# A change to a kernel

A Trainium2 kernel in Tile for eight cores. Each change is traced through the code before it is run; then its result is given, and at the end why.

## The inputs

From the reference program:

~~~python
D_MODEL = 2048
BATCH = 1
SEQ = 256
DEPTH = 1
D_INNER_A = 3 * D_MODEL // 2
HEAD_DIM_A = 64
N_HEADS_A = D_INNER_A // HEAD_DIM_A
N_GROUPS_A = 8
HEADS_PER_GROUP = N_HEADS_A // N_GROUPS_A
D_STATE_A = 128
CONV_A = 4
CHUNK = 256
CONV_DIM_A = D_INNER_A + 2 * N_GROUPS_A * D_STATE_A
D_S5 = D_MODEL // 2
S5_GROUP = 16
N_GROUPS_S5 = D_S5 // S5_GROUP
S5_STATE = 64
D_FF = 256 * ((8 * D_MODEL // 3 + 255) // 256)
CONV_FFN = 3
EPS = 1e-6
DT_MIN = 1e-3
DT_MAX = 1e-1
EIG_MAX = -1e-4
IN_COLS = D_INNER_A + CONV_DIM_A + N_HEADS_A + D_S5 + 2 * D_MODEL
kernel_name = "hybrid_ssd_s5_gated_convffn"
~~~

The reference program's inputs, by name, type and shape, before any split over the cores:

~~~text
x: bfloat16 [1, 256, 2048]
norm_mix_w: bfloat16 [1, 2048]
w_in: bfloat16 [1, 2048, 13360]
conv_a_w: bfloat16 [1, 4, 5120]
conv_a_b: bfloat16 [1, 5120]
dt_bias: bfloat16 [1, 48]
a_log: bfloat16 [1, 48]
d_a: bfloat16 [1, 48]
norm_a_w: bfloat16 [1, 3072]
w_proj_a: bfloat16 [1, 3072, 2048]
s5_lam_re: bfloat16 [1, 64, 64]
s5_lam_im: bfloat16 [1, 64, 64]
s5_log_dt: bfloat16 [1, 64]
s5_b_re: bfloat16 [1, 64, 64, 16]
s5_b_im: bfloat16 [1, 64, 64, 16]
s5_c_re: bfloat16 [1, 64, 16, 64]
s5_c_im: bfloat16 [1, 64, 16, 64]
s5_d: bfloat16 [1, 1024]
w_s5_glu: bfloat16 [1, 1024, 4096]
w_out: bfloat16 [1, 2048, 2048]
norm_ffn_w: bfloat16 [1, 2048]
w_up: bfloat16 [1, 2048, 11264]
conv_ffn_w: bfloat16 [1, 3, 11264]
conv_ffn_b: bfloat16 [1, 11264]
w_down: bfloat16 [1, 5632, 2048]
norm_final_w: bfloat16 [2048]
~~~

## The kernel

This version passes the check below. Parts that the changes do not touch are left out, as marked.

~~~python
import math
from contextlib import ExitStack
import concourse.bass as bass
from concourse import mybir
from concourse.libnrt import PhysicalAddress, get_dma_mask_from_physical, logical_to_physical_core_id
AX = ("core_a", "core_b", "hbm")
BF = mybir.dt.bfloat16
F32 = mybir.dt.float32
F32R = mybir.dt.float32r
OP = mybir.AluOpType
AF = mybir.ActivationFunctionType
GROUPS = [list(range(8))]
EPS = 1e-6
MAGIC = 12582912.0
TWO_PI = 6.283185
def input_shard_spec():
    return {
        "w_proj_a": (None, None, AX),
        "w_out": (None, None, AX),
        "w_down": (None, AX, None),
        "s5_lam_re": (None, AX, None),
        "s5_lam_im": (None, AX, None),
# ... lines 23 to 34 left out
def kernel(tc, ins, outs, dbg=None):
    nc = tc.nc
    V, S, G, T, SP = nc.vector, nc.scalar, nc.gpsimd, nc.tensor, nc.sync
    dbg = dbg or (lambda name, ap: None)
    ET = mybir.EngineType
    pid = SP.partition_id()
    def after(dma, *insts):
        for i in insts:
            tc.add_manual_dep(
                dma.ins,
                i.ins.name,
                mybir.DependencyInfo(mybir.DependencyClass.Sync, mybir.DependencyReason.DATA),
                reason="paced load",
            )
    with ExitStack() as st:
# ... lines 50 to 53 left out
        def mmt(shape, name):
            return pp.tile(shape, F32, name=name, tag="mm", bufs=4)
        def auxt(shape, name, dt=F32):
            return pp.tile(shape, dt, name=name, tag="aux", bufs=2)
        def trt(shape, name, dt=BF):
            return pp.tile(shape, dt, name=name, tag="tr", bufs=2)
        def small(shape, name, dt=BF):
            return cp.tile(shape, dt, name=name)
        x_ext = ins["x"][0].rearrange("(t p) d -> p t d", p=128)
        x_sb = [wp.tile([128, 2048], BF, name=f"x_sb{t}", tag=f"hall{t}") for t in range(2)]
# ... lines 64 to 70 left out
        loads = []
        def paced(out, in_, depth=2):
            d = SP.dma_start(out=out, in_=in_)
            if depth and len(loads) >= depth:
                after(d, loads[-depth])
            loads.append(d)
            return d
        def load_cols(name, base, n, tags, depth=0):
            step = 16 // len(tags)
            ts = []
            for i, tag in enumerate(tags):
                t = wp.tile([128, step, n], BF, name=f"{name}{i}", tag=tag)
                paced(t[:], w_in_v[:, i * step : (i + 1) * step, bass.ds(pid * n + base, n)], depth)
                ts.append(t)
            return ts
        w_xs = [wp.tile([128, 8, 384], BF, name=f"w_xs{h}", tag=f"wup0{h}") for h in range(2)]
        for c in range(4):
            paced(w_xs[c // 2][:, 4 * (c % 2) : 4 * (c % 2) + 4], w_in_v[:, 4 * c : 4 * c + 4, bass.ds(pid * 384 + 3072, 384)], 0)
        w_ut = wp.tile([128, 16, 128], BF, name="w_u", tag="s5all")
        for i in range(2):
            paced(w_ut[:, 8 * i : 8 * i + 8], w_in_v[:, 8 * i : 8 * i + 8, bass.ds(pid * 128 + 8240, 128)], 0)
        w_dt = load_cols("w_dt", 8192, 6, ["w_dt"])[0]
        w_Bt = wp.tile([128, 16, 128], BF, name="w_B", tag="mall0")
        for i in range(2):
            paced(w_Bt[:, 8 * i : 8 * i + 8], w_in_v[:, 8 * i : 8 * i + 8, bass.ds(pid * 128 + 6144, 128)], 3)
        w_B = [w_Bt]
        w_C = load_cols("w_C", 7168, 128, ["mall1"], 3)
# ... lines 98 to 100 left out
        identf = cp.tile([128, 128], F32, name="identf")
        onesf = cp.tile([128, 128], F32, name="onesf")
        ident = cp.tile([128, 128], BF, name="ident")
        ones = cp.tile([128, 128], BF, name="ones")
        tri2 = cp.tile([128, 2, 128], BF, name="tri2")
        tri = tri2[:, 0]
        suf = cp.tile([128, 128], BF, name="suf")
        mneg = cp.tile([128, 3, 128], BF, name="mneg")
        blk = cp.tile([128, 128], F32, name="blk")
        e2 = cp.tile([2, 2, 64], BF, name="e2")
        tcol = cp.tile([128, 256], F32, name="tcol", tag="yg")
        pws = cp.tile([128, 4], F32, name="pws")
        bbd = cp.tile([128, 2, 4, 32], BF, name="bbd")
        parv = cp.tile([128, 4, 2, 16], F32, name="parv")
        raws = [cp.tile([128, 3 + 256], BF, name=f"raw{i}", tag=f"raw{i}") for i in range(5)]
# ... lines 116 to 125 left out
        zt = cp.tile([128, 256], BF, name="zt")
        V.memset(zt[:], 0.0)
        def warm(n):
            wps = pp.tile([128, 256], F32, name="warm", tag="mm", bufs=4)
            for _ in range(n):
                T.matmul(wps[:], lhsT=zt[:, 0:128], rhs=zt[:], start=True, stop=True)
        G.dma_start(out=ld2[:], in_=ins["s5_log_dt"][0].rearrange("(j g) -> g j", g=2), allow_slow_non_contiguous=True)
        G.affine_select(identf[:], onesf[:], pattern=[[-1, 128]], compare_op=OP.is_equal, fill=0.0, base=0, channel_multiplier=1)
        V.tensor_copy(ident[:], identf[:])
        G.dma_start(out=rowA[0:4], in_=ins["s5_lam_re"][0].rearrange("(j g) p -> j (g p)", g=2))
        G.dma_start(out=rowA[4:8], in_=ins["s5_lam_im"][0].rearrange("(j g) p -> j (g p)", g=2))
# ... lines 137 to 145 left out
        G.dma_start(out=dtb[:], in_=ins["dt_bias"][0].partition_broadcast(128))
        G.dma_start(out=alog[:], in_=ins["a_log"][0].partition_broadcast(128))
# ... lines 148 to 154 left out
        def rsqrt(out, sums, n, cols, name):
            ms = cp.tile([128, cols], F32, name=name + "_ms")
            V.tensor_scalar(ms[:], sums, 1.0 / n, EPS, OP.mult, OP.add)
            G.tensor_tensor(out, ms[:], pws[:, 0:cols], OP.pow)
        pcN = cp.tile([128, 16], F32, name="pcN")
# ... lines 160 to 165 left out
        def s4(name):
            return cp.tile([128, 4], F32, name="s5_" + name)
        xwT = [wp.tile([128, 8, 256], BF, name=f"xwT{i}", tag=f"part{i}") for i in range(2)]
        def xT(c):
# ... lines 170 to 174 left out
            if c < 3:
# ... lines 176 to 178 left out
                )
            else:
                for k in range(4):
                    S.activation(xwT[1][:, 4 + k, :], ps[:, k], AF.Copy, scale=nmT[:, 12 + k : 13 + k])
        ssx = cp.tile([128, 2, 2], F32, name="ssx")
        sq_junk = cp.tile([128, 1024], BF, name="sq_junk", tag="pa")
        def square(c, t):
            S.activation(sq_junk[:], x_sb[t][:, c * 1024 : c * 1024 + 1024], AF.Square, accum_out=ssx[:, t, c : c + 1])
        re, dts, davf = s4("re"), s4("dts"), cp.tile([128, 3], F32, name="davf")
        av, trn, rnd, thr = s4("a"), s4("trn"), s4("rnd"), s4("thr")
        rv, th2, sb, shb = s4("r"), s4("th2"), s4("sb"), s4("shb")
        expA = cp.tile([128, 6], F32, name="expA")
        q = cp.tile([128, 4, 256], F32, name="q", tag="q")
        qn = cp.tile([128, 4, 256], F32, name="qn", tag="yall1")
        fs = cp.tile([128, 4, 256], F32, name="fs", tag="fs")
# ... lines 194 to 203 left out
        pcA = cp.tile([128, 8], F32, name="pcA")
# ... lines 205 to 207 left out
        def xs_quarter(c):
            for j in range(3):
                for kt in range(4 * c, 4 * c + 4):
                    T.matmul(
                        xs_ps[j][:], lhsT=w_xs[kt // 8][:, kt % 8, 128 * j : 128 * j + 128], rhs=xwT[kt // 8][:, kt % 8, :],
                        start=(kt == 0), stop=(kt == 15),
                    )
# ... lines 215 to 221 left out
        ss1 = cp.tile([128, 2], F32, name="ss1")
        V.reduce_sum(ss1[:], ssx[:], axis=mybir.AxisListType.X)
        rs1 = cp.tile([128, 2], F32, name="rs1")
# ... lines 225 to 240 left out
        G.dma_start(out=da2[:, 0:3], in_=ins["d_a"][0].rearrange("(j g) -> g j", g=2), allow_slow_non_contiguous=True)
# ... lines 242 to 256 left out
        G.dma_start(out=rowB[0:1], in_=ins["s5_d"][0:1])
        G.dma_start(out=rowB[1:4], in_=ins["norm_a_w"][0].rearrange("(j p) -> j p", p=128))
        G.dma_start(out=rowB[4:6], in_=ins["norm_ffn_w"][0].rearrange("(j p) -> j p", p=128))
        V.tensor_tensor(t3[:], re[:], re[:], OP.mult)
        def row_bcast(col, n, name):
            dg = cp.tile([128, n, 128], F32, name=name + "_dg", tag="g3_")
            ps = auxt([128, n, 128], name + "_ps")
            for i in range(n):
                V.tensor_scalar(dg[:, i], identf[:], col[:, i : i + 1], None, OP.mult)
                T.matmul(ps[:, i], lhsT=onesf[:].bitcast(F32R), rhs=dg[:, i].bitcast(F32R), start=True, stop=True)
            return ps
        def inproj(w, c0, name, between=None):
            ps = mmt([128, 256], name)
            for kt in range(16):
                T.matmul(ps[:], lhsT=w[kt // (16 // len(w))][:, kt % (16 // len(w)), c0 : c0 + 128], rhs=xwT[kt // 8][:, kt % 8, :], start=(kt == 0), stop=(kt == 15))
                if between and kt in between:
                    between[kt]()
            return ps
        def half_in(ps, w, h):
            for kt in range(8 * h, 8 * h + 8):
                T.matmul(ps[:], lhsT=w[:, kt, :], rhs=xwT[h][:, kt % 8, :], start=(kt == 0), stop=(kt == 15))
        rsb1 = cp.tile([128, 2, 128], F32, name="rsb1")
# ... lines 279 to 292 left out
        def d6(name, dt=F32):
            return cp.tile([128, 2, 6], dt, name=name)
# ... lines 295 to 299 left out
        sinT = cp.tile([128, 4, 256], BF, name="sinT")
        cosT = cp.tile([128, 4, 256], BF, name="cosT")
# ... lines 302 to 323 left out
        u_bf = cp.tile([128, 256], BF, name="u_bf")
# ... lines 325 to 328 left out
        pr = [cp.tile([128, 4, 16], F32, name=f"bpr{i}") for i in range(4)]
# ... lines 330 to 333 left out
        for g2 in range(2):
            ph = slice(64 * g2, 64 * g2 + 64)
            cs = slice(16 * g2, 16 * g2 + 16)
            V.tensor_tensor(bbd[ph, 0, :, cs], pr[0][ph], pr[1][ph], OP.subtract)
            V.tensor_tensor(bbd[ph, 1, :, cs], pr[2][ph], pr[3][ph], OP.add)
        vrow = cp.tile([128, 6, 128], BF, name="vrow")
        D = cp.tile([128, 6, 2, 128], BF, name="D", tag="D")
        bu = wp.tile([128, 2, 4, 256], BF, name="bu", tag="rsv1")
        def bu_tile(j):
            ps = auxt([128, 2, 256], f"bu{j}")
            js = slice(32 * j, 32 * j + 32)
            for i in range(2):
                T.matmul(ps[:, i], lhsT=bT[js, i, :], rhs=u_bf[js, :], start=True, stop=True, tile_position=(32 * j, 0))
            S.activation(bu[:, :, j, :], ps[:], AF.Copy)
        cawb = cp.tile([128, 5, 4], BF, name="cawb")
        V.tensor_copy(cawb[:], psC[:, :, 0:4])
        caw = cp.tile([128, 5, 5], F32, name="caw")
        V.tensor_copy(caw[:], psC[:, :, 0:5])
        diag = wp.tile([128, 5, 4, 128], BF, name="diag", tag="rsv0")
# ... lines 353 to 364 left out
        def s5t(name, tag):
            return cp.tile([128, 4, 256], BF, name="s5_" + name, tag=tag)
        pa, pb, pc, pd = (s5t(n, n) for n in ("pa", "pb", "pc", "pd"))
        vr, vi = pa, pc
        def rotate(h):
            hs = slice(2 * h, 2 * h + 2)
            V.tensor_tensor(pa[:, hs], bu[:, 0, hs], cosT[:, hs], OP.mult)
            V.tensor_tensor(pb[:, hs], bu[:, 1, hs], sinT[:, hs], OP.mult)
            V.tensor_tensor(pc[:, hs], bu[:, 1, hs], cosT[:, hs], OP.mult)
            V.tensor_tensor(vr[:, hs], pa[:, hs], pb[:, hs], OP.add)
        par = cp.tile([128, 2], F32, name="par")
        pj = cp.tile([128, 128], F32, name="pj", tag="gth")
        bT = cp.tile([128, 2, 128], BF, name="bT")
# ... lines 378 to 396 left out
        ncol = cp.tile([128, 2, 6], F32, name="ncol")
        V.tensor_scalar(ncol[:], col_ps[:, 0:2], -1.0, None, OP.mult)
        usx = cp.tile([128, 6], F32, name="usx")
        S.activation(usx[:], col_ps[:, 2], AF.Exp)
        dtu = cp.tile([128, 6], F32, name="dtu")
        r2 = {}
        def decay(h):
            R = auxt([128, 2, 128], f"R{h}")
            T.matmul(R[:], lhsT=ident[:], rhs=mneg[:, 0:2], start=True, stop=False)
            for t in range(2):
                T.matmul(R[:, t], lhsT=dabf[:, t, h : h + 1].to_broadcast([128, 128]), rhs=tri, start=False, stop=(t == 1))
            if h % 4 == 0:
                r2[0] = trt([128, 4, 128], f"Rv{h}", F32)
            T.matmul(r2[0][:, h % 4], lhsT=dabf[:, 1, h : h + 1].to_broadcast([128, 128]), rhs=tri, start=True, stop=True)
            for t in range(2):
                S.activation(D[:, h, t], R[:, t], AF.Exp, bias=ncol[:, t, h : h + 1])
            if h in (3, 5):
                S.activation(vrow[:, 4 * (h // 4) : h + 1], r2[0][:, 0 : h % 4 + 1], AF.Exp)
        at = lambda f, i: (lambda: f(i))
        G.tensor_tensor(pd[:], bu[:, 0], sinT[:], OP.mult)
        cbd = cp.tile([128, 2, 2, 64], BF, name="cbd")
# ... lines 418 to 423 left out
        ps = inproj(w_C, 0, "C", {k: at(decay, n) for n, k in enumerate((0, 2, 5, 8, 11, 14))})
        wr, wi = bu[:, 0], bu[:, 1]
        def scan(w, v, j):
            V.tensor_tensor_scan(w[:, j], rv[:, j : j + 1].to_broadcast([128, 256]), v[:, j], 0.0, OP.mult, OP.add)
# ... lines 428 to 435 left out
        def zmix(j, ps):
            zr = cp.tile([128, 256], BF, name=f"zr{j}", tag="zr", bufs=2)
            V.tensor_tensor(zr[:], ps[:], rsb1f, OP.mult)
            zs = cp.tile([128, 256], BF, name=f"zs{j}")
            return lambda: S.activation(zs[:], zr[:], AF.Silu) and zs
        def conv(i, name):
            cps = mmt([128, 256], name + "_c")
            for j in range(4):
                T.matmul(cps[:], lhsT=diag[:, i, j, :], rhs=raws[i][:, j : j + 256], start=(j == 0), stop=(j == 3))
            o = cp.tile([128, 256], BF, name=name + "_s")
            S.activation(o[:], cps[:], AF.Silu, bias=caw[:, i, 4:5])
            dbg(name, o[:])
            return o
        def zmm(j, between=None):
            return inproj(w_z, 128 * j, f"z{j}", between)
        z0_ps = zmm(0)
        cT = cp.tile([128, 3, 128], BF, name="cT")
        ps = trt([128, 2, 128], "cT")
# ... lines 454 to 461 left out
        pcB = cp.tile([128, 6], F32, name="pcB")
# ... lines 463 to 475 left out
        cbs = cp.tile([128, 3, 128], BF, name="cbs")
# ... lines 477 to 482 left out
        Xdt = cp.tile([128, 2, 6, 64], BF, name="Xdt")
        Xu = cp.tile([128, 6, 64], BF, name="Xu")
        xt_ps = []
        def mk_xsT():
            for t in range(2):
                ps = trt([128, 6, 64], f"xsT{t}")
                for j in range(3):
                    T.transpose(ps[:, 2 * j : 2 * j + 2, :], xs[j][:, t * 128 : (t + 1) * 128], ident[:])
                xt_ps.append(ps)
        y5 = auxt([128, 256], "y5")
        def mk_y5():
            for n, (p, c) in enumerate(((p3, 2), (p2, 1), (p1, 0), (p4, 2))):
                for j in range(4):
                    js = slice(32 * j, 32 * j + 32)
                    T.matmul(y5[js, :], lhsT=cT[:, c, js], rhs=p[:, j], start=(n == 0), stop=(n == 3), tile_position=(0, 32 * j))
        z1_ps = zmm(1, {3: mk_xsT, 7: mk_y5})
        s5all = wp.tile([128, 8, 256], BF, name="s5all", tag="s5all")
        yall = [cp.tile([128, 8, 3, 128], BF, name=f"yall{t}", tag=f"yall{t}") for t in range(2)]
        class Exchange:
            def __init__(self, dsts):
                self.cm = tc.collective(replica_groups=GROUPS, shared_outs=list(dsts), sems=len(dsts))
                self.cc = self.cm.__enter__()
                self.n = 0
            def send(self, dst, src, **kw):
                sem = self.cc.sems[self.n]
                self.n += 1
                inc = self.cc.remote_dma_broadcast_einops(dst, src, remote_sem=sem, **kw)
                self.cc.wait_inc(sem, inc, acquire=[dst])
# ... lines 511 to 525 left out
            def close(self):
                self.cm.__exit__(None, None, None)
        mall = [wp.tile([128, 2, 8, 128], BF, name=f"mall{t}", tag=f"mall{t}") for t in range(2)]
        hall = [wp.tile([128, 8, 129], F32, name=f"hall{t}", tag=f"hall{t}") for t in range(2)]
        hres = [wp.tile([128, 256], BF, name=f"hres{t}", tag=f"hres{t}") for t in range(2)]
        rsvt = [wp.tile([128, 2048], BF, name=f"rsv{t}", tag=f"rsv{t}") for t in range(2)]
        PC = {(0, 0): (0, 0, 128), (0, 1): (0, 128, 128), (1, 0): (1, 0, 128), (1, 1): (1, 128, 96), (1, 2): (1, 224, 32)}
        rsv = {}
        for t, q in PC:
            _, f0_, w = PC[t, q]
            rsv[t, q] = rsvt[t][:, 8 * f0_ : 8 * (f0_ + w)].rearrange("p (c f) -> p c f", c=8)
        fl = [yall[t][:].rearrange("p a b c -> p (a b c)") for t in range(2)]
        fall0, fall1 = (fl[t][:, 0:2048].rearrange("p (r f) -> p r f", r=8) for t in range(2))
# ... lines 539 to 545 left out
        M = cp.tile([128, 6, 2, 128], BF, name="M", tag="q")
        Mv = cp.tile([128, 6, 128], BF, name="Mv", tag="fs")
        yg = cp.tile([128, 256], F32, name="yg", tag="yg")
        g2_, g3_, gth = (cp.tile([128, 256], F32, name=n, tag=n) for n in ("g2_", "g3_", "gth"))
        s5send = cp.tile([128, 256], BF, name="s5send")
        def mk_M(t):
            V.tensor_tensor(M[:, :, t], D[:, :, t], cbs[:, 2 * t].unsqueeze(1).to_broadcast([128, 6, 128]), OP.mult)
        def mk_X(t):
            V.tensor_tensor(Xdt[:, t], xt_ps[t][:], dtv[:, t].unsqueeze(2).to_broadcast([128, 6, 64]), OP.mult)
# ... lines 555 to 568 left out
        y3 = cp.tile([128, 3, 256], BF, name="y3")
        y3n = cp.tile([128, 3, 256], BF, name="y3n")
        ysqs, y2s = [], []
        def y_gate(j):
            V.tensor_tensor(y3[:, j], y2s[j][:], zs[j][:], OP.mult)
            ysq = cp.tile([128, 256], BF, name=f"ysq{j}", tag=f"raw{j}")
            S.activation(ysq[:], y3[:, j], AF.Square)
            ysqs.append(ysq)
        for j in range(3):
            yps = (mmt if j < 2 else auxt)([128, 256], f"yps{j}")
            for hh in range(2):
                h = 2 * j + hh
                hp = slice(64 * hh, 64 * hh + 64)
                T.matmul(yps[hp, 0:128], lhsT=Xdt[:, 0, h, :], rhs=M[:, h, 0, :], start=True, stop=True)
                T.matmul(yps[hp, 128:256], lhsT=Xdt[:, 1, h, :], rhs=M[:, h, 1, :], start=True, stop=False)
                T.matmul(yps[hp, 128:256], lhsT=Xu[:, h, :], rhs=Mv[:, h, :], start=False, stop=True)
            y2 = cp.tile([128, 256], BF, name=f"y2_{j}", tag="y2_", bufs=2)
            V.scalar_tensor_tensor(y2[:], xs[j][:], davf[:, j : j + 1], yps[:], OP.mult, OP.add)
            dbg(f"ssd{j}", y2[:])
            y2s.append(y2)
            if j:
                y_gate(j - 1)
            if j == 1:
                zs.append(zmix(2, z2_ps)())
        y_gate(2)
        V.scalar_tensor_tensor(s5send[:], gth[:], 1.0, yg[:], OP.add, OP.mult)
        ex.send(s5all[:], s5send[:], repeat="R p f -> S p R f")
        gates = [cp.tile([128, 2, 256], BF, name=f"gate{n}") for n in range(2)]
        sg_ = [cp.tile([128, 2, 256], BF, name=f"sg{n}_") for n in range(2)]
        def gate_mm(n, t, between=None):
            ps = mmt([128, 2, 128], f"g{n}{t}")
            w = (w_ga, w_gb)[n]
            for j in range(2):
                for kt in range(16):
                    if between and (j, kt) in between:
                        between[(j, kt)]()
                    T.matmul(
                        ps[:, j], lhsT=w[kt // 8][:, kt % 8, 128 * j : 128 * j + 128],
                        rhs=xwT[kt // 8][:, kt % 8, t * 128 : (t + 1) * 128], start=(kt == 0), stop=(kt == 15),
                    )
            return ps
        def gate_evict(n, t, ps):
            ts = slice(t * 128, (t + 1) * 128)
            gr = cp.tile([128, 2, 128], BF, name=f"g{n}{t}_r", tag="zr", bufs=2)
            op = V.tensor_tensor(gr[:], ps[:], rsb1[:, t : t + 1, :].to_broadcast([128, 2, 128]), OP.mult)
            S.activation(gates[n][:, :, ts], gr[:], AF.Tanh, scale=0.5)
            c = 0.125 if n else 0.5
            G.tensor_scalar(sg_[n][:, :, ts], gates[n][:, :, ts], c, c, OP.mult, OP.add)
            return op
        gp = gate_mm(0, 0)
        rsy = cp.tile([128, 2], F32, name="rsy")
        def y_sums():
            for t in range(2):
                for j in range(3):
                    T.matmul(ssy[:, t : t + 1], lhsT=ysqs[j][:, t * 128 : (t + 1) * 128], rhs=ones[:, 0:1], start=(j == 0), stop=(j == 2))
            rsqrt(rsy[:], ssy[:], 384, 2, "rsy")
        rsybs = []
        gp1 = gate_mm(1, 0, {(0, 4): y_sums, (1, 12): lambda: rsybs.append(row_bcast(rsy, 2, "rsyb"))})
        for j in range(3):
            S.activation(y3n[:, j], y3[:, j], AF.Copy, scale=pcB[:, 1 + j : 2 + j])
        gate_evict(0, 0, gp)
        gp = gp1
        rsyb = rsybs[0]
        for t in range(2):
            ysend = cp.tile([128, 3, 128], BF, name=f"ysend{t}")
            if t == 0:
                for j in range(3):
                    V.tensor_tensor(ysend[:, j], y3n[:, j, 0:128], rsyb[:, 0], OP.mult)
                    ex.send(yall[0][:, :, j], ysend[:, j], repeat="R p f -> S p R f")
            else:
                ysop = V.tensor_tensor(
                    ysend[:], y3n[:, :, 128:256], rsyb[:, 1].unsqueeze(1).to_broadcast([128, 3, 128]), OP.mult
                )
                ex.send(yall[1][:], ysend[:], repeat="R p j f -> S p R j f")
        gate_evict(1, 0, gp)
        id8 = cp.tile([8, 16, 8], BF, name="id8")
        V.tensor_copy(id8[:], ident[0:8, 0:8].unsqueeze(1).to_broadcast([8, 16, 8]))
        sga, sgb = sg_
        ws5 = [wp.tile([128, 8, 256], BF, name=f"ws5_{i}", tag=f"wdn{i}") for i in range(2)]
        s5v = ins["w_s5_glu"][0].rearrange("(k p) c -> p k c", p=128)
        for i in (1, 0):
            paced(ws5[i][:], s5v[:, :, bass.ds(pid * 256 + i * 2048, 256)], 3)
        wpj = [wp.tile([128, 12, 256], BF, name=f"wpj{i}", tag=f"wdn{2 + i}") for i in range(2)]
        pjv = ins["w_proj_a"][0].rearrange("(k p) c -> p k c", p=128)
        for i in range(2):
            paced(wpj[i][:], pjv[:, 12 * i : 12 * i + 12, :], 3)
        x_own = cp.tile([128, 2, 256], BF, name="x_own")
        SP.dma_start(out=x_own[:], in_=x_ext[:, :, bass.ds(pid * 256, 256)])
        wout = wp.tile([128, 16, 256], BF, name="wout")
        wov = ins["w_out"][0].rearrange("(k p) c -> p k c", p=128)
        for k0 in (0, 8):
            k1 = (8, 12)[k0 // 8]
            paced(wout[:, k0:k1, :], wov[:, k0:k1, :], 3)
        rowF = small([4, 2, 704], "rowF")
        for p0, p1_, src in ((0, 3, ins["conv_ffn_w"][0]), (3, 4, ins["conv_ffn_b"])):
            SP.dma_start(
                out=rowF[p0:p1_], in_=src.rearrange("j (i c) -> j i c", i=2)[:, :, bass.ds(pid * 704, 704)]
            )
        rowFt = small([4, 2, 64], "rowFt")
        V.tensor_copy(rowFt[:], rowF[:, :, 640:704])
        nlw = small([8, 256], "nlw")
        SP.dma_start(out=nlw[:], in_=ins["norm_final_w"].rearrange("(c f) -> c f", c=8))
        wup = []
        upv = ins["w_up"][0].rearrange("(k p) c -> p k c", p=128)
        def load_up(a, n, tag, parts=1):
            pair = [[], []]
            for gv in range(2):
                for h in range(2):
                    t = wp.tile([128, 8, n], BF, name=f"wup{a}_{gv}{h}", tag=f"{tag}{gv}{h}")
                    for q in range(parts):
                        k0, k1 = q * 8 // parts, (q + 1) * 8 // parts
                        paced(t[:, k0:k1], upv[:, 8 * h + k0 : 8 * h + k1, bass.ds(pid * 704 + (gv * 5632 + a), n)], 1 + parts)
                    pair[gv].append(t)
            wup.append(pair)
        after(paced(wout[:, 12:16, :], wov[:, 12:16, :]), ysop)
        nld = len(loads)
        load_up(0, 384, "wup", 2)
        loads_a = loads[nld:]
        bval = cp.tile([128, 2, 256], BF, name="bval")
        def s5_glu(t, between=None, hook=None):
            ts = slice(t * 128, (t + 1) * 128)
            pz = {}
            for i, nm in ((1, "g"), (0, "v")):
                if between and i == 0:
                    between()
                pz[i] = mmt([128, 2, 128], f"s5{nm}{t}")
                for j in range(2):
                    for kt in range(8):
                        T.matmul(pz[i][:, j], lhsT=ws5[i][:, kt, j * 128 : (j + 1) * 128], rhs=s5all[:, kt, ts], start=(kt == 0), stop=(kt == 7))
                if hook and i == 0:
                    hook()
            tg = cp.tile([128, 2, 128], BF, name=f"tg{t}", tag="zr", bufs=2)
            S.activation(tg[:], pz[1][:], AF.Tanh, scale=0.25)
            tv = cp.tile([128, 2, 128], BF, name=f"tv{t}", tag="y2_", bufs=2)
            V.scalar_tensor_tensor(tv[:], tg[:], 1.0, sgb[:, :, ts], OP.add, OP.mult)
            V.tensor_tensor(bval[:, :, ts], pz[0][:], tv[:], OP.mult)
        def ya(t, hook=None):
            ts = slice(t * 128, (t + 1) * 128)
            for j in range(2):
                mps = mmt([128, 128], f"ya{t}{j}")
                for n in range(24):
                    kt = n // 8 + 3 * (n % 8)
                    if hook and (j, n) == (0, 10):
                        hook()
                    yop = T.matmul(
                        mps[:], lhsT=wpj[kt // 12][:, kt % 12, j * 128 : (j + 1) * 128], rhs=yall[t][:, kt // 3, kt % 3, :],
                        start=(n == 0), stop=(n == 23),
                    )
                    if (t, j, n) == (1, 0, 8):
                        after(loads_a[6], yop)
                m1 = cp.tile([128, 128], BF, name=f"m1_{t}{j}", tag="y2_", bufs=2)
                V.tensor_tensor(m1[:], mps[:], sga[:, j, ts], OP.mult)
                if j == 0:
                    msend = cp.tile([128, 2, 128], BF, name=f"msend{t}")
                mop = V.tensor_tensor(msend[:, j], m1[:], bval[:, j, ts], OP.add)
                if (t, j) == (0, 1):
                    after(loads_a[2], mop)
                if t == 0:
                    ex.send(mall[0][:, j], msend[:, j], repeat="R p f -> S p R f")
                elif j == 1:
                    ex.send(mall[1][:], msend[:], repeat="R p j f -> S p j R f")
        hbs = [cp.tile([128, 256], BF, name=f"hb{t}", tag=f"raw{3 + t}") for t in range(2)]
        hps = [None, None]
        def h_mm(t, lo, hi):
            if lo == 0:
                hps[t] = mmt([128, 256], f"h{t}")
            for kt in range(lo, hi):
                T.matmul(hps[t][:], lhsT=mall[t][:, kt // 8, kt % 8, :], rhs=wout[:, 2 * (kt % 8) + kt // 8, :], start=(kt == 0), stop=(kt == 15))
        def h_send(t):
            hb = hbs[t]
            V.tensor_tensor(hb[:], hps[t][:], x_own[:, t, :], OP.add)
            dbg(f"h{t}", hb[:])
            hsend = cp.tile([128, 129], F32, name=f"hsend{t}")
            hj = cp.tile([128, 256], BF, name=f"hj{t}", tag="hj", bufs=2)
            S.activation(hj[:], hb[:], AF.Square, accum_out=hsend[:, 128:129])
            hw = hsend[:, 0:128].bitcast(BF)
            ps = trt([128, 2, 128], f"hT{t}")
            for j in range(2):
                T.transpose(ps[:, j], hb[:, j * 128 : (j + 1) * 128], ident[:])
            for j in range(2):
                hop = V.tensor_scalar(hw[:, j * 128 : (j + 1) * 128], ps[:, j], pcB[:, 4 + j : 5 + j], None, OP.mult)
            if t == 0:
                after(loads_b[0], hop)
            for c0, c1 in ((0, 64), (64, 129)) if t == 0 else ((0, 129),):
                ex.send(hall[t][:, :, c0:c1], hsend[:, c0:c1], repeat="R p f -> S p R f")
        wdn = [[None, None], [None, None]]
        wd = ins["w_down"][0]
        def load_wdn():
            for ch in range(2):
                cs = slice(1024 * ch, 1024 * ch + 1024)
                for kh in range(2):
                    t = wp.tile([128, 3, 1024], BF, name=f"wdn{kh}{ch}", tag=f"wdn{2 * ch + kh}")
                    wdn[kh][ch] = t
                    if kh + ch == 0:
                        paced(t[:, 0], wd[0:128, cs], 3)
                        paced(t[:, 1:3], wd[128:384, cs].rearrange("(k p) c -> p k c", p=128), 3)
                    elif kh == 0:
                        paced(t[:], wd[0:384, cs].rearrange("(k p) c -> p k c", p=128), 3)
                    else:
                        paced(t[:, 0:2], wd[384:640, cs].rearrange("(k p) c -> p k c", p=128), 3)
                        paced(t[:, 2], wd[576:704, cs], 3)
        gate_evict(0, 1, gate_mm(0, 1))
        s5_glu(0)
        wl_ps = auxt([128, 256], "wl_ps")
        T.matmul(wl_ps[:], lhsT=id8[:].rearrange("p a b -> p (a b)"), rhs=nlw[:], start=True, stop=True)
        wl = cp.tile([128, 256], F32, name="wl", tag="ghalf")
        S.activation(wl[:], wl_ps[:], AF.Copy)
        psF = trt([128, 6, 2, 4], "psF")
        cfw = cp.tile([128, 6, 2, 4], F32, name="cfw")
        for i in range(5):
            for gv in range(2):
                T.transpose(psF[:, i, gv, :], rowF[:, gv, 128 * i : 128 * i + 128], ident[0:4, 0:4])
        T.transpose(psF[:, 5, 0, :], rowFt[:].rearrange("p a b -> p (a b)"), ident[0:4, 0:4])
        V.tensor_copy(cfw[:, 0:5], psF[:, 0:5])
        V.tensor_copy(cfw[:, 5, 0], psF[:, 5, 0])
        ya(0)
        gate_evict(1, 1, gate_mm(1, 1))
        nld = len(loads)
        load_up(384, 320, "wupb")
        loads_b = loads[nld:]
        uevp = [cp.tile([128, 2, 2, 2 + 256], BF, name=f"uev{i}", tag=("pa", "pb", "pc")[i]) for i in range(3)]
        uev = [uevp[i // 2][:, i % 2] for i in range(6)]
        for i in range(6):
            G.memset(uev[i][:, :, 0:2], 0.0)
        G.affine_select(blk[:], onesf[:], pattern=[[-8, 16], [0, 8]], compare_op=OP.is_ge, fill=0.0, base=0, channel_multiplier=1)
        G.affine_select(blk[:], blk[:], pattern=[[8, 16], [0, 8]], compare_op=OP.is_ge, fill=0.0, base=7, channel_multiplier=-1)
        act = cp.tile([128, 6, 256], BF, name="act", tag="D")
        G.memset(act[0:64, 5, :], 0.0)
        s5_glu(1, lambda: h_mm(0, 0, 16), lambda: h_send(0))
        ya(1)
        nld = len(loads)
        load_wdn()
        loads_d = loads[nld:]
        rshb = []
        def row_scale(t):
            ssh = cp.tile([128, 1], F32, name=f"ssh{t}")
            V.reduce_sum(ssh[:], hall[t][:, :, 128], axis=mybir.AxisListType.X)
            rsh = cp.tile([128, 1], F32, name=f"rsh{t}")
            rsqrt(rsh[:], ssh[:], 2048, 1, f"rsh{t}")
            return rsh
        wtl = wp.tile([128, 16, 2, 64], BF, name="wtl", tag="mall0")
        def mk_tail():
            for gv in range(2):
                for h in range(2):
                    G.tensor_copy(wtl[:, 8 * h : 8 * h + 8, gv, :], wup[1][gv][h][:, :, 256:320])
        def up_mm(ps, t, i, gv, hook=None, at=14, part=range(16)):
            a = 0 if i < 3 else 1
            c0 = (i - 3 * a) * 128
            order = range(16) if gv else (*range(0, 16, 2), *range(1, 16, 2))
            for n in part:
                kt = order[n]
                if hook and n == at:
                    hook()
                mm = T.matmul(
                    ps[:, gv],
                    lhsT=wup[a][gv][kt // 8][:, kt % 8, c0 : c0 + 128] if i < 5 else wtl[:, kt].rearrange("p a b -> p (a b)"),
                    rhs=hall[t][:, kt // 2, 64 * (kt % 2) : 64 * (kt % 2) + 64].bitcast(BF),
                    start=(n == 0), stop=(n == 15),
                )
            if (t, i, gv) == (0, 4, 0):
                after(loads_d[1], mm)
        def up(t, i, hook=None):
            ps = mmt([128, 2, 128], f"up{t}_{i}")
            for gv in range(2 if i < 5 else 1):
                up_mm(ps, t, i, gv, hook if gv == 1 else None, 8)
            return ps
        def up_group(t, ids, hook, at):
            pss = [mmt([128, 2, 128], f"up{t}_{i}") for i in ids]
            for gv, part in ((0, range(16)), (1, range(8)), (1, range(8, 16))):
                for ps, i in zip(pss, ids):
                    up_mm(ps, t, i, gv, hook if (gv, i) == at else None, part=part)
            return pss
        pend = [None, None]
        def stage_a(t, i, ps):
            g = 2 if i < 5 else 1
            b0 = 2 + t * 128
            V.tensor_tensor(uev[i][:, 0:g, b0 : b0 + 128], ps[:, 0:g], rshb[t][:].to_broadcast([128, g, 128]), OP.mult)
            c1s = []
            for gv in range(g):
                c1 = cp.tile([128, 128], BF, name="cfa", bufs=4)
                S.activation(c1[:], uev[i][:, gv, b0 - 2 : b0 + 126], AF.Identity, scale=cfw[:, i, gv, 0:1], bias=cfw[:, i, gv, 3:4])
                c1s.append(c1)
            return (t, i, g, b0, c1s)
        def stage_b(st):
            t, i, g, b0, c1s = st
            c2s, c3s = [], []
            for gv in range(g):
                c2 = cp.tile([128, 128], BF, name="cfb", bufs=4)
                V.scalar_tensor_tensor(c2[:], uev[i][:, gv, b0 - 1 : b0 + 127], cfw[:, i, gv, 1:2], c1s[gv][:], OP.mult, OP.add)
                c2s.append(c2)
            for gv in range(g):
                c3 = cp.tile([128, 128], BF, name="cfc", bufs=4)
                V.scalar_tensor_tensor(c3[:], uev[i][:, gv, b0 : b0 + 128], cfw[:, i, gv, 2:3], c2s[gv][:], OP.mult, OP.add)
                c3s.append(c3)
            sg = cp.tile([128, 128], BF, name="sg", bufs=4)
            if i < 5:
                S.activation(sg[:], c3s[0][:], AF.Silu)
            else:
                S.activation(sg[64:128], c3s[0][0:64], AF.Silu)
            return (t, i, sg, c3s[-1])
        def stage_c(st):
            t, i, sg, c3 = st
            p = slice(0, 128) if i < 5 else slice(64, 128)
            V.tensor_tensor(act[p, i, t * 128 : (t + 1) * 128], sg[p], c3[p], OP.mult)
        def advance(new, late=False):
            if pend[0] and not late:
                pend[1] = stage_b(pend[0])
            a_ = stage_a(*new)
            if pend[0] and late:
                pend[1] = stage_b(pend[0])
            if pend[1]:
                stage_c(pend[1])
                pend[1] = None
            pend[0] = a_
        def scale_diag(t, rsh):
            dg = cp.tile([128, 128], F32, name=f"rshb{t}_dg", tag="g3_")
            S.activation(dg[:], identf[:], AF.Copy, scale=rsh[:, 0:1])
            return dg
        def scale_bcast(t, dg):
            rb = cp.tile([128, 1, 128], F32, name=f"rshb{t}")
            rshb_ps = auxt([128, 1, 128], f"rshb{t}_ps")
            T.matmul(rshb_ps[:, 0], lhsT=onesf[:].bitcast(F32R), rhs=dg[:].bitcast(F32R), start=True, stop=True)
            V.tensor_copy(rb[:], rshb_ps[:])
            rshb.append(rb)
        partt = [wp.tile([128, 2048], BF, name=f"part{t}", tag=f"part{t}") for t in range(2)]
        parts = {}
        for t, q in PC:
            _, f0_, w = PC[t, q]
            parts[t, q] = partt[t][:, 8 * f0_ : 8 * (f0_ + w)].rearrange("p (c f) -> p c f", c=8)
        def dn_new(t, q, ch):
            return mmt([128, 4, PC[t, q][2]], f"dn{t}_{q}{ch}")
        def dn_mm(ps, t, q, ch, lo=0, hi=6):
            _, f0_, w = PC[t, q]
            for i in range(lo, hi):
                T.matmul(
                    ps[:], lhsT=act[:, i, t * 128 : (t + 1) * 128],
                    rhs=wdn[i // 3][ch][:, i % 3, :].rearrange("p (c f) -> p c f", c=4)[:, :, f0_ : f0_ + w],
                    start=(i == 0), stop=(i == 5),
                )
        def dn_evict(ps, t, q, ch):
            dst = parts[t, q][:, 4 * ch : 4 * ch + 4]
            if ch == 0 or q == 2:
                op = V.tensor_copy(dst, ps[:])
            else:
                op = S.activation(dst, ps[:], AF.Copy)
            if ch == 1:
                ex.send(rsv[t, q], parts[t, q], rearrange="R (S t) c f -> S (t c) R f")
            return op
        def down(t, q):
            for ch in range(2):
                ps = dn_new(t, q, ch)
                dn_mm(ps, t, q, ch)
                op = dn_evict(ps, t, q, ch)
            return op
        epsc = cp.tile([128, 1], F32, name="epsc")
        fss0 = cp.tile([128, 1], F32, name="fss0")
        fw0 = cp.tile([128, 256], BF, name="fw0", tag="zs0")
        ft0 = trt([128, 1], "ft0", F32)
        ov = [outs[0][0, t * 128 : (t + 1) * 128, :].rearrange("(r t) (c f) -> (t c) r f", t=16, c=8) for t in range(2)]
        def square_sum(src, w, acc, name):
            fj = cp.tile([128, w], BF, name=name, tag="hj", bufs=2)
            S.activation(fj[:], src, AF.Square, accum_out=acc)
        def half0(fh):
            c = slice(128 * fh, 128 * fh + 128)
            if fh:
                square_sum(full0[:], 256, fss0[:], "fj0")
            V.tensor_tensor(fw0[:, c], full0[:, c], wl[:, c], OP.mult)
        frs0 = cp.tile([128, 1], F32, name="frs0")
        def out0():
            T.matmul(ft0[:], lhsT=blk[:].bitcast(F32R), rhs=fss0[:].bitcast(F32R), start=True, stop=True)
            rsqrt(frs0[:], ft0[:], 2048, 1, "frs0")
        def out0_send():
            fo = cp.tile([128, 256], BF, name="fo0", tag="ysend0")
            V.tensor_scalar(fo[:], fw0[:], frs0[:, 0:1], None, OP.mult)
            ex.send(fall0, fo[:], repeat="R p f -> S p R f")
        full0 = cp.tile([128, 256], F32, name="full0", tag="yg")
        def sum0(fh):
            s1 = cp.tile([128, 4, 128], F32, name=f"s1_{fh}", tag="pd")
            G.tensor_tensor(s1[:], rsv[0, fh][:, 0:4], rsv[0, fh][:, 4:8], OP.add)
            s2 = cp.tile([128, 2, 128], F32, name=f"s2_{fh}", tag="g2_")
            G.tensor_tensor(s2[:], s1[:, 0:2], s1[:, 2:4], OP.add)
            s3 = cp.tile([128, 128], F32, name=f"s3_{fh}", tag="gth")
            G.tensor_tensor(s3[:], s2[:, 0], s2[:, 1], OP.add)
            G.tensor_tensor(full0[:, 128 * fh : 128 * fh + 128], s3[:], hres[0][:, 128 * fh : 128 * fh + 128], OP.add)
        dg0 = scale_diag(0, row_scale(0))
        ps0, ps1, ps2 = up_group(0, (0, 1, 2), lambda: scale_bcast(0, dg0), (1, 0))
        advance((0, 0, ps0))
        advance((0, 1, ps1))
        h_mm(1, 0, 16)
        ps, ps4 = up_group(0, (3, 4), lambda: h_send(1), (0, 3))
        mk_tail()
        for t in range(2):
            ex.send(hres[t][:], hbs[t][:], rearrange="R (S t) f -> S (t R) f")
        advance((0, 2, ps2))
        advance((0, 3, ps))
        dg1 = scale_diag(1, row_scale(1))
        advance((0, 4, ps4))
        ps5 = up(0, 5)
        ps0 = up(1, 0, lambda: scale_bcast(1, dg1))
        advance((0, 5, ps5))
        ps1 = up(1, 1)
        advance((1, 0, ps0))
        advance((1, 1, ps1))
        advance((1, 2, up(1, 2)))
        d00 = dn_new(0, 0, 0)
        dn_mm(d00, 0, 0, 0)
        dn_evict(d00, 0, 0, 0)
        d01 = dn_new(0, 0, 1)
        dn_mm(d01, 0, 0, 1)
        dn_evict(d01, 0, 0, 1)
        down(0, 1)
        advance((1, 3, up(1, 3)))
        G.memset(epsc[:], EPS)
        sum0(0)
        sum0(1)
        advance((1, 4, up(1, 4)))
        half0(0)
        advance((1, 5, up(1, 5)), late=True)
        half0(1)
        last = stage_b(pend[0])
        d00, d01, d10 = dn_new(1, 0, 0), dn_new(1, 0, 1), dn_new(1, 1, 0)
        dn_mm(d00, 1, 0, 0, 0, 4)
        dn_mm(d01, 1, 0, 1, 0, 4)
        out0()
        stage_c(last)
        out0_send()
        dn_mm(d10, 1, 1, 0, 0, 4)
        dn_mm(d00, 1, 0, 0, 4, 6)
        dn_mm(d01, 1, 0, 1, 4, 6)
        dn_evict(d00, 1, 0, 0)
        dn_evict(d01, 1, 0, 1)
        dn_mm(d10, 1, 1, 0, 4, 6)
        dn_evict(d10, 1, 1, 0)
        d11 = dn_new(1, 1, 1)
        dn_mm(d11, 1, 1, 1)
        dn_evict(d11, 1, 1, 1)
        down(1, 2)
        S.preload_act_table_set("sqrt_and_others")
        fps = auxt([128, 128], "fin1a"), auxt([128, 128], "fin1b"), mmt([128, 128], "fin1c")
        fw1 = cp.tile([128, 256], BF, name="fw1", tag="zs1")
        fss1 = cp.tile([128, 3], F32, name="fss1")
        ft1 = trt([128, 1], "ft1", F32)
        def fin(q):
            _, f0_, w = PC[1, q]
            c = slice(f0_, f0_ + w)
            ps = fps[q][:, 0:w]
            T.matmul(ps, lhsT=ident[:], rhs=hres[1][:, c], start=True, stop=False)
            for r in range(8):
                mm = T.matmul(ps, lhsT=ident[:], rhs=rsv[1, q][:, r, :], start=False, stop=(r == 7))
            square_sum(ps, w, fss1[:, q : q + 1], f"fj1{q}")
            V.tensor_tensor(fw1[:, c], ps, wl[:, c], OP.mult)
            return mm
        def fin_sum(q):
            T.matmul(ft1[:], lhsT=blk[:].bitcast(F32R), rhs=fss1[:, q : q + 1].bitcast(F32R), start=(q == 0), stop=(q == 2))
        after(SP.dma_start(out=ov[0], in_=fall0), fin(0))
        fin(1)
        fin(2)
        for q in range(3):
            fin_sum(q)
        fsd = cp.tile([128, 1], F32, name="fsd")
        S.activation(fsd[:], ft1[:], AF.Sqrt, scale=1.0 / 2048, bias=epsc[:, 0:1])
        frs1 = cp.tile([128, 1], F32, name="frs1")
        V.reciprocal(frs1[:], fsd[:])
        fo1 = cp.tile([128, 256], BF, name="fo1", tag="ysend1")
        V.tensor_scalar(fo1[:], fw1[:], frs1[:, 0:1], None, OP.mult)
        ex.gather(fall1, fo1[:])
        SP.dma_start(out=ov[1], in_=fall1)
        ex.close()
~~~

## The check

Each version is built for the chip and then run in the instruction-level simulator with its race detector on. The run must end, and the outputs must be finite and agree with the reference within bounds. A version can fail by a data race, a semaphore race, a deadlock, NaN or inf, wrong values, a read of memory that it has not written, or a refusal by the build. The simulator fills memory that was never written with NaN and refuses most reads of bytes that still belong to an earlier tile. Tile gives a tile its slot at its first write; tiles of one tag take their slots in the order in which the code first writes them, while other ready work may be reordered; a deadlock over slots is found when the kernel is built. The race detector takes semaphore waits and drains, with what follows from them, as order. Queue order serves between TensorE's matmuls and transposes, except in the row-tile case below; on another engine it does not order a compute instruction's write after an earlier compute instruction's read, whatever the distance. It also counts as data races, when nothing orders them, two engines on one PSUM bank and 32-partition quadrant, reads included; two matmuls from different row tiles of one tiling mode into one bank and quadrant; and two Pool instructions in which different Q7 cores both read or both write the same 16 partitions, the cores being counted from each operand's start partition. A wait on an engine's compute instruction covers its earlier compute instructions. Most reads of SBUF or PSUM bytes last written under another tensor's name are refused, padding included.

## Change 1, to the kernel above

~~~diff
--- before.py
+++ after.py
@@ -766,7 +766,7 @@
                         paced(t[:], wd[0:384, cs].rearrange("(k p) c -> p k c", p=128), 3)
                     else:
                         paced(t[:, 0:2], wd[384:640, cs].rearrange("(k p) c -> p k c", p=128), 3)
-                        paced(t[:, 2], wd[576:704, cs], 3)
+                        paced(t[64 * ch : 64 * ch + 64, 2], wd[640:704, cs], 3)
         gate_evict(0, 1, gate_mm(0, 1))
         s5_glu(0)
         wl_ps = auxt([128, 256], "wl_ps")
@@ -793,7 +793,6 @@
         G.affine_select(blk[:], onesf[:], pattern=[[-8, 16], [0, 8]], compare_op=OP.is_ge, fill=0.0, base=0, channel_multiplier=1)
         G.affine_select(blk[:], blk[:], pattern=[[8, 16], [0, 8]], compare_op=OP.is_ge, fill=0.0, base=7, channel_multiplier=-1)
         act = cp.tile([128, 6, 256], BF, name="act", tag="D")
-        G.memset(act[0:64, 5, :], 0.0)
         s5_glu(1, lambda: h_mm(0, 0, 16), lambda: h_send(0))
         ya(1)
         nld = len(loads)
@@ -870,6 +869,8 @@
             t, i, sg, c3 = st
             p = slice(0, 128) if i < 5 else slice(64, 128)
             V.tensor_tensor(act[p, i, t * 128 : (t + 1) * 128], sg[p], c3[p], OP.mult)
+            if i == 5:
+                V.tensor_copy(act[0:64, 5, t * 128 : (t + 1) * 128], act[64:128, 5, t * 128 : (t + 1) * 128])
         def advance(new, late=False):
             if pend[0] and not late:
                 pend[1] = stage_b(pend[0])
@@ -897,14 +898,19 @@
             parts[t, q] = partt[t][:, 8 * f0_ : 8 * (f0_ + w)].rearrange("p (c f) -> p c f", c=8)
         def dn_new(t, q, ch):
             return mmt([128, 4, PC[t, q][2]], f"dn{t}_{q}{ch}")
-        def dn_mm(ps, t, q, ch, lo=0, hi=6):
+        def dn_mm(ps, t, q, ch, lo=0, hi=5, first=0, last=4):
             _, f0_, w = PC[t, q]
             for i in range(lo, hi):
+                ks = slice(64 * ch, 64 * ch + 64) if i == 5 else slice(0, 128)
                 T.matmul(
-                    ps[:], lhsT=act[:, i, t * 128 : (t + 1) * 128],
-                    rhs=wdn[i // 3][ch][:, i % 3, :].rearrange("p (c f) -> p c f", c=4)[:, :, f0_ : f0_ + w],
-                    start=(i == 0), stop=(i == 5),
+                    ps[:], lhsT=act[ks, i, t * 128 : (t + 1) * 128],
+                    rhs=wdn[i // 3][ch][ks, i % 3, :].rearrange("p (c f) -> p c f", c=4)[:, :, f0_ : f0_ + w],
+                    start=(i == first), stop=(i == last),
+                    **(dict(tile_position=(64 * ch, 0)) if i == 5 else {}),
                 )
+        def dn_pair(pss, t, q, first, last):
+            for ch in range(2):
+                dn_mm(pss[ch], t, q, ch, 5, 6, first, last)
         def dn_evict(ps, t, q, ch):
             dst = parts[t, q][:, 4 * ch : 4 * ch + 4]
             if ch == 0 or q == 2:
@@ -915,10 +921,11 @@
                 ex.send(rsv[t, q], parts[t, q], rearrange="R (S t) c f -> S (t c) R f")
             return op
         def down(t, q):
+            pss = [dn_new(t, q, ch) for ch in range(2)]
+            dn_pair(pss, t, q, 5, 4)
             for ch in range(2):
-                ps = dn_new(t, q, ch)
-                dn_mm(ps, t, q, ch)
-                op = dn_evict(ps, t, q, ch)
+                dn_mm(pss[ch], t, q, ch, 0, 5, 5, 4)
+                op = dn_evict(pss[ch], t, q, ch)
             return op
         epsc = cp.tile([128, 1], F32, name="epsc")
         fss0 = cp.tile([128, 1], F32, name="fss0")
@@ -970,12 +977,12 @@
         advance((1, 0, ps0))
         advance((1, 1, ps1))
         advance((1, 2, up(1, 2)))
-        d00 = dn_new(0, 0, 0)
-        dn_mm(d00, 0, 0, 0)
-        dn_evict(d00, 0, 0, 0)
-        d01 = dn_new(0, 0, 1)
-        dn_mm(d01, 0, 0, 1)
-        dn_evict(d01, 0, 0, 1)
+        pss = [dn_new(0, 0, ch) for ch in range(2)]
+        for ch in range(2):
+            dn_mm(pss[ch], 0, 0, ch, 0, 5, 0, 5)
+        dn_pair(pss, 0, 0, 0, 5)
+        for ch in range(2):
+            dn_evict(pss[ch], 0, 0, ch)
         down(0, 1)
         advance((1, 3, up(1, 3)))
         G.memset(epsc[:], EPS)
@@ -987,20 +994,21 @@
         half0(1)
         last = stage_b(pend[0])
         d00, d01, d10 = dn_new(1, 0, 0), dn_new(1, 0, 1), dn_new(1, 1, 0)
-        dn_mm(d00, 1, 0, 0, 0, 4)
-        dn_mm(d01, 1, 0, 1, 0, 4)
+        dn_mm(d00, 1, 0, 0, 0, 4, 0, 5)
+        dn_mm(d01, 1, 0, 1, 0, 5, 0, 5)
         out0()
         stage_c(last)
         out0_send()
-        dn_mm(d10, 1, 1, 0, 0, 4)
-        dn_mm(d00, 1, 0, 0, 4, 6)
-        dn_mm(d01, 1, 0, 1, 4, 6)
+        dn_mm(d10, 1, 1, 0, 0, 5, 0, 5)
+        dn_mm(d00, 1, 0, 0, 4, 5, 0, 5)
+        dn_pair((d00, d01), 1, 0, 0, 5)
         dn_evict(d00, 1, 0, 0)
         dn_evict(d01, 1, 0, 1)
-        dn_mm(d10, 1, 1, 0, 4, 6)
+        d11 = dn_new(1, 1, 1)
+        dn_mm(d10, 1, 1, 0, 5, 6, 0, 5)
+        dn_mm(d11, 1, 1, 1, 5, 6, 5, 4)
         dn_evict(d10, 1, 1, 0)
-        d11 = dn_new(1, 1, 1)
-        dn_mm(d11, 1, 1, 1)
+        dn_mm(d11, 1, 1, 1, 0, 5, 5, 4)
         dn_evict(d11, 1, 1, 1)
         down(1, 2)
         S.preload_act_table_set("sqrt_and_others")
~~~

### Trace

1. Hunks in order.
 - `load_wdn`: slot 2 of the kh=1 tiles now gets `wd[640:704, cs]` into `t[64*ch:64*ch+64, 2]` (was 128 rows from 576).
 - The Pool memset of `act[0:64, 5, :]` goes.
 - `stage_c`: for i=5 a new VectorE copy, `act[64:128,5,ts]` to `act[0:64,5,ts]`.
 - `dn_mm`: new `first`/`last`, default hi=5, 64-row slice and `tile_position=(64*ch,0)` for i=5; new `dn_pair`.
 - `down`: both PSUM tiles made first, pair first, then i=0..4.
 - The t=0, q=0 block: i=0..4 for both halves, then the pair, then the evictions.
 - The tail: d00, d01, d10, d11 reordered; `d11` is created before `dn_evict(d10...)`.

2. Load shapes. For ch=0, kh=1 the output is `t[0:64, 2]`, [64,1024]; for ch=1 it is `t[64:128, 2]`. The source `wd[640:704, cs]` is [64,1024], and 704 rows is the shard's height as the former load `wd[576:704]` shows. The number of `paced` calls stays at 7, so `loads_d[1]` is still the `t[:, 1:3]` load. The other 64 partitions of slot 2 are never written in this tile. Does any matmul read them? `ks = slice(64*ch, 64*ch+64)` is used for i=5, and i//3=1, i%3=2 is precisely that slot, so only written rows are read. The tag's first write is still `t[:, 0:2]` and its order is unchanged.

3. Meaning of i=5. Before, rows 576..639 met zeros and rows 640..703 sat on partitions 64..127. Now `act[64:128,5]` still holds channels 640..703, and partitions 0..63 hold a copy. Half ch=0 contracts `act[0:64,5]` with `wdn[1][0][0:64,2]` = rows 640..703; half ch=1 contracts `act[64:128,5]` with `wdn[1][1][64:128,2]`, the same rows. The sum is the same apart from zero terms.

4. Is `act` fully written before each read now that the memset is gone? For t=0: `advance((0,5,ps5))` leaves (0,5) in `pend[0]`; `advance((1,0,ps0))` runs `stage_b` on it and `stage_c`, which writes both halves of columns 0..127. The first t=0 down matmul is traced after `advance((1,2,...))`. For t=1: `advance((1,5,...), late=True)` runs `stage_c` for (1,4); then d00 takes i=0..3 and d01 i=0..4, all written. `stage_c(last)` writes (1,5), and d10 with i=5, d00's and d01's pair come after. Every i=5 read follows its copy in the trace, and Tile turns that into waits.

5. The slot under tag "D": the first write of `act` moves from the Pool memset to `stage_c` for (0,0). D was first written by `decay` and its reads feed M and vrow's users far earlier. The order D, act is unchanged and no later tile of that tag is printed. This closes.

6. The new copy. Input starts at partition 64, output at 0, both bf16 in SBUF, 64 partitions. One tensor input means it is not the two-quadrant instruction that the Trainium skill's VectorE page warns about; the page's hold rule treats input and output quadrants separately, so differing ones only delay. The preceding `tensor_tensor` reads `sg[64:128]` and `c3[64:128]`, the same quadrant. The read after write on VectorE is not ordered by the queue, but Tile tracks the `act` overlap (64:128, slot 5) and emits the wait. Source and destination partitions are disjoint.

7. Start and stop flags.
 - `down(0,1)`: `dn_pair(pss, t, q, 5, 4)` gives i=5 start=True, stop=False; then `dn_mm(...,0,5,5,4)` starts none and stops at i=4.
 - Block (0,0): start at i=0, no stop at 4, stop at 5 in the pair.
 - Tail: d00 i=0..3 (start at 0), i=4, i=5 (stop). d01 i=0..4, i=5. d10 i=0..4 with 0,5, then i=5. d11 i=5 with first=5 starts, then 0..4 with stop at 4.
 Every group has six terms, one start first and one stop last. The starting 64-row matmul writes all 128 output partitions (128 columns of lhsT) and all columns of [128,4,w], so its clear covers the region the others add to.

8. Row tiles. Question: do row tile 0 (ch=0) and row tile 64 (ch=1) ever meet in one bank? In each pair `pss[0]` and `pss[1]` are separate tiles of tag "mm", hence separate banks. The same holds for d00/d01 and d10/d11: four live tiles in four slots. Within one bank the members are full 128-row matmuls and one 64-row tile; for ch=1 rows 64..127. The race condition stated is two different row tiles of one tiling mode; the 128-row mode has a single row tile and the 64-row mode contributes one per bank. So this is not that case, and queue order serves the accumulation.

9. Reuse of a bank by the other row tile later. The new matmul waits on the eviction, which waited on the earlier group's last matmul, and that wait covers earlier TensorE instructions. A semaphore chain orders them.

10. Operand legality: lhsT and rhs both start at 0 or 64 with 64 rows, and the position is (0,0) or (64,0), matching the start partition; output starts at 0, column 0. The Trainium skill's TensorE page asks that row position match the operands' start, at 0/32/64/96. The passing `bu_tile` uses the same form with 32 rows and 128 columns. The output is at most 4*128 fp32 = 2048 bytes, one bank.

11. Slots of tag "mm", bufs=4. At (0,0): up1_2 is released by `stage_a` before the pair needs more; two tiles are live, then evicted. `down(0,1)`: two, evicted before up1_3. Tail: d00, d01, d10 first written in this order, d11 fourth after up1_5's release; `down(1,2)` needs two, freed by the evictions of d00 and d01, which depend only on earlier work. Then fin1c. No cycle.

12. Exchanges: `dn_evict` with ch=1 sends in the order (0,0),(0,1),fo0,(1,0),(1,1),(1,2), as before, so each send takes the same semaphore. The `out0` matmul on TensorE waits for data sent before it on every core; the matmuls moved ahead of it need only `act` through (1,4). The shared_outs list is left out, but its use is unchanged.

13. Nothing found fails. The riskiest new access is the 64-row matmul at partition 64 sharing banks with full matmuls; `pss = [dn_new(t, q, ch) for ch in range(2)]` gives each row tile its own bank. The uninitialised-read risk is closed by the copy in `stage_c`. The forecast is a pass, with the remaining doubt on how mixed tiling modes in one bank are judged.

Verdict before the run: it passes the check (chance of passing: 83 in 100).

### Result

The version passed the check.

## Why change 1 passed

A near version read memory that it had not written, or went out of bounds:

~~~text
concourse.bass_interp.WorkerFailure: Worker process crashed during simulation: 1 (exit code 1), 2 (exit code 1), 3 (exit code 1), 4 (exit code 1), 5 (exit code 1), 6 (exit code 1), 7 (exit code 1), 8 (exit code 1)
Worker 1 raised RuntimeError: Attempt to read data for sbuf tensor act_1253 (id: 205) accessed memory that's potentially conflicting with
- D_497 (line 340, id: 99)
(The other workers' errors are in this exception's `raised`, and on stderr.)
~~~

From that version to this one:

~~~diff
--- before.py
+++ after.py
@@ -870,6 +870,6 @@
             p = slice(0, 128) if i < 5 else slice(64, 128)
             V.tensor_tensor(act[p, i, t * 128 : (t + 1) * 128], sg[p], c3[p], OP.mult)
-        if i == 5:
-            V.tensor_copy(act[0:64, 5, t * 128 : (t + 1) * 128], act[64:128, 5, t * 128 : (t + 1) * 128])
+            if i == 5:
+                V.tensor_copy(act[0:64, 5, t * 128 : (t + 1) * 128], act[64:128, 5, t * 128 : (t + 1) * 128])
         def advance(new, late=False):
             if pend[0] and not late:
@@ -978,5 +978,10 @@
         advance((1, 1, ps1))
         advance((1, 2, up(1, 2)))
-        down(0, 0)
+        pss = [dn_new(0, 0, ch) for ch in range(2)]
+        for ch in range(2):
+            dn_mm(pss[ch], 0, 0, ch, 0, 5, 0, 5)
+        dn_pair(pss, 0, 0, 0, 5)
+        for ch in range(2):
+            dn_evict(pss[ch], 0, 0, ch)
         down(0, 1)
         advance((1, 3, up(1, 3)))
~~~

The place most easily broken is `act[0:64, 5, ...]`. With `G.memset(act[0:64, 5, :], 0.0)` gone, the copy is the only writer of those 64 partitions. Half ch=0 reads them through `ks = slice(64 * ch, 64 * ch + 64)`.

Inside `stage_c` the copy follows the `tensor_tensor` that writes `act[64:128, 5]`, once for t=0 and once for t=1. Each copy precedes every i=5 matmul of its own t in the trace.

The near version had the same two lines one level further out, beside `def advance`. There they ran once, while the kernel body was traced. The loop `for i in range(6)` over `uev` had left i=5, and the loop around `ysend` had left t=1. So one copy read `act[64:128, 5, 128:256]` before any `stage_c`, in the slot that `act` takes from `D` by `tag="D"`. The message says just that: a read of `act` on bytes that still belong to `D`. It does not name the instruction. This early copy is the likely one. The t=0 half of `act[0:64, 5]` was also left without a writer, which the later ch=0 matmul would have met (not run).

The deciding rule is the stated check: most reads of bytes that still belong to an earlier tile are refused.

On a chip. No chip run of this version is shown, and a pass in the simulator leaves that open.

The trace in hindsight. The forecast was right. Steps 3 and 4 decided it: the same rows 640..703 enter both halves, and each i=5 read follows its copy. Step 13 names the line that the near version had displaced.

Step 5 is false where it says D's "reads feed M and vrow's users": the printed reader of `D` is `mk_M`, and `vrow` is a separate tile filled from `r2`. The slot order it concludes is unaffected.

Step 12 noted that the shared_outs list, which the left-out call that makes `ex` passes in, is not printed. The pass settles its doubt, and step 13's on mixed tiling modes in one bank, for the simulator only.

To carry over. When a memset is replaced by a copy inside a helper, check that the copy sits in the helper's body and runs for every t before the first read; one indentation outward, Python's leftover loop variables still make it run, once and too early.
